# A change to a kernel

A Trainium2 kernel in raw Bass. Each change is traced through the code before it is run; then its result is given, and at the end why.

## The inputs

From the reference program:

~~~python
D_MODEL = 1024
BATCH = 1
SEQ = 2048
DEPTH = 2
DEC_BATCH = 1
DEC_SEQ = 256
PAST_LEN = 128
N_MIXERS = 2
N_ATTN_LAYERS = (DEPTH + 1) // 2
N_FNET_LAYERS = DEPTH // 2
DA_HEADS = 8
DA_HEAD_DIM = D_MODEL // DA_HEADS // 2
DA_V_DIM = 2 * DA_HEAD_DIM
FN_GROUPS = 8
FN_GROUP_DIM = D_MODEL // FN_GROUPS
Q_BLOCK = 128
EPS = 1e-6
SUBLN_EPS = 1e-5
LAMBDA_STD = 0.1
kernel_name = "diffattn_fnet_interleaved_encoder"
_drawn_inputs = setup_inputs
def setup_inputs(seed: int = 0) -> dict:
    key = jax.random.key(seed)
    ks = jax.random.split(key, 16)
    D = D_MODEL
    na, nf = N_ATTN_LAYERS, N_FNET_LAYERS
    nrm = jax.random.normal
    return {
        "x_prompt": nrm(ks[0], (BATCH, SEQ, D), jnp.float32),
        "x_sample": nrm(ks[1], (DEC_BATCH, DEC_SEQ, D), jnp.float32),
        "attn_norm": 1.0 + 0.01 * nrm(ks[2], (na, D), jnp.float32),
        "attn_w_in": nrm(ks[3], (na, D, 4 * D), jnp.float32) * D ** -0.5,
        "attn_lambda_q1": LAMBDA_STD * nrm(ks[4], (na, DA_HEAD_DIM), jnp.float32),
        "attn_lambda_k1": LAMBDA_STD * nrm(ks[5], (na, DA_HEAD_DIM), jnp.float32),
        "attn_lambda_q2": LAMBDA_STD * nrm(ks[6], (na, DA_HEAD_DIM), jnp.float32),
        "attn_lambda_k2": LAMBDA_STD * nrm(ks[7], (na, DA_HEAD_DIM), jnp.float32),
        "attn_subln": 1.0 + 0.01 * nrm(ks[8], (na, DA_V_DIM), jnp.float32),
        "attn_w_out": nrm(ks[9], (na, D, D), jnp.float32) * D ** -0.5,
        "fnet_norm": 1.0 + 0.01 * nrm(ks[10], (nf, D), jnp.float32),
        "fnet_w_in": nrm(ks[11], (nf, D, 2 * D), jnp.float32) * D ** -0.5,
        "fnet_w_out": nrm(ks[12], (nf, D, D), jnp.float32) * D ** -0.5,
        "final_norm": 1.0 + 0.01 * nrm(ks[13], (D,), jnp.float32),
    }
def setup_inputs(seed=0):
    import zlib
    import numpy as np
    out = dict(_drawn_inputs(seed))
    spreads = {}
    factors = {'attn_norm': 5.878,
     'attn_lambda_k1': 3.78,
     'attn_lambda_q2': 3.988,
     'attn_subln': 8.0,
     'fnet_norm': 8.0,
     'final_norm': 5.483}
    for name, (base, spread) in spreads.items():
        noise = np.random.default_rng([zlib.crc32(name.encode()), seed]).standard_normal(out[name].shape)
        drawn = base * np.exp(spread * noise) if base else spread * noise
        out[name] = __import__('jax').numpy.asarray(drawn.astype(out[name].dtype))
    for name, factor in factors.items():
        out[name] = (out[name] * factor).astype(out[name].dtype)
    return out
~~~

## The kernel

This version passes the check below. Parts that the changes do not touch are left out, as marked.

~~~python
import math
from contextlib import ExitStack
import numpy as np
import concourse.bass as bass
from concourse import mybir
F32 = mybir.dt.float32
F32R = mybir.dt.float32r
ALU = mybir.AluOpType
ACT = mybir.ActivationFunctionType
AX_X = mybir.AxisListType.X
P = 128
D = 1024
KB = D // P
S_PROMPT, S_SAMPLE = 2048, 256
T = S_PROMPT + S_SAMPLE
HEADS = 8
HD = 64
GROUP = 512
# ... lines 19 to 26 left out
def wait(eng, sem, value):
    if not (isinstance(value, int) and value <= 0):
        eng.wait_ge(sem, value)
# ... lines 30 to 34 left out
class Memory:
# ... lines 36 to 42 left out
    def ps(self, name, shape, dt=F32):
        return self.stack.enter_context(self.nc.psum_tensor(f"{self.tag}_{name}", shape, dt))
    def sem(self, name):
        self.sems.append(self.nc.alloc_semaphore(f"{self.tag}_{name}"))
# ... lines 47 to 66 left out
def attend_ahead(b, qk_hi, qk_lo, consts):
    S, PAIR = S_PROMPT, 2 * P
    loads = []
    for n in range(2):
        key = qk_hi[HEADS, HD * n:HD * n + HD, 0:S]
        loads += [(b["ka"][0:HD, n], key), (b["ka"][HD:P, n], key)]
    loads.append((b["kb"][0:HD], qk_lo[HEADS, 0:HD, 0:S]))
    loads.append((b["kb"][HD:], consts["position"]))
    hi, lo = (x[0, :, 0:PAIR].rearrange("(n p) t -> p n t", p=HD) for x in (qk_hi, qk_lo))
    loads += [(b["qa"][0:HD], hi), (b["qa"][HD:P], lo), (b["qb"][0:HD], hi)]
    loads += [(b["qb"][HD:, n], consts["penalty"][0, :, 0:PAIR]) for n in range(2)]
# ... lines 78 to 118 left out
def three_pass(pe, out, a_hi, a_lo, b_hi, b_lo, ks, first=True, last=True):
    mm = None
    for n, k in enumerate(ks):
        pe.matmul(out, a_hi(k), b_hi(k), start=first and n == 0, stop=False)
        pe.matmul(out, a_hi(k), b_lo(k), start=False, stop=False)
        mm = pe.matmul(out, a_lo(k), b_hi(k), start=False, stop=last and n == len(ks) - 1)
# ... lines 125 to 131 left out
def project_quads(nc, tag, w_dram, norm_dram, sections, x_cols, copies, arena, ahead):
# ... lines 133 to 138 left out
    SPLITS = sum(n for n, kind, _ in sections if kind == "split") // 2
    with ExitStack() as stack:
# ... lines 141 to 159 left out
        acc = m.ps("acc", [P, 8, GROUP])
# ... lines 161 to 179 left out
        def stored_before(n):
            return 16 * sum(stores(q) for q in range(n % 2, n, 2))
        def splits_before(n):
            return sum(kind_of(q) == "split" for q in range(n))
        def acts_before(n):
            return 4 * sum(kind_of(q) != "plain" for q in range(n))
# ... lines 186 to 195 left out
        for n in range(QUADS):
            for i in range(SETS):
                places += [("squares",) + squares_at(n, i)] if squares_at(n, i) else []
                places.append((n, i))
        place_no = {x: at for at, x in enumerate(places)}
        def bank_of(x):
            return acc[:, place_no[x] % BANKS, :COLS]
# ... lines 203 to 221 left out
        def sums_upto(s):
            return len(SUMMED) * (s // SETS) + sum(i in SUMMED for i in range(s % SETS + 1))
        def w_scratch(s):
            return acc[:, BANKS + s % 2]
# ... lines 226 to 230 left out
        def unit(p, e):
            half, kk = unit_at(p, e)
            return h[:, 2 * kk:2 * kk + 2, half]
# ... lines 234 to 240 left out
        with nc.Block() as block:
# ... lines 242 to 405 left out
            def _(act):
# ... lines 407 to 410 left out
                def weight_high(s):
# ... lines 412 to 421 left out
                    act.activation(wh[:, s % RING], src, ACT.Copy).then_inc(w_hi, 1)
                    wait(act, w_lo, s - 1)
                    act.activation(w_scratch(s).rearrange("p (k n) -> p k n", n=P), src, ACT.Copy).then_inc(w_up, 1)
                def x_high(p, i):
# ... lines 426 to 431 left out
                    act.activation(xh[:, i], x_source(p, i), ACT.Copy).then_inc(x_hi, 1)
# ... lines 433 to 437 left out
                def take(n, i, k):
# ... lines 439 to 441 left out
                    act.activation(tile(n, k), bank(n, i), ACT.Copy).then_inc(copies_out, 1)
                def finish(n, k):
# ... lines 444 to 449 left out
                    else:
                        act.activation(tile_hi(n, k), tile(n, k), ACT.Copy).then_inc(out_hi, 1)
# ... lines 452 to 602 left out
def lambda_load(sp, lam, vectors):
    for n, v in enumerate(vectors):
# ... lines 605 to 618 left out
def attend(nc, qk_hi, qk_lo, v_dram, o_dram, consts, lam_vectors, copies, first, rows, subln, ahead, ahead_branch, ahead_gate):
    S, NB = S_PROMPT, S_PROMPT // P
    PAIR = 2 * P
    NP = NB // 2
    NC = NB // 4
    HALF = 2 * GROUP
    RING = 3
    STEPS = NB + 1
    SAMPLE = NB
    SHORT, T0 = S_SAMPLE, S_PROMPT
    SCORES = 4 * NB + 2
    OUTS = NP + 1
    assert SCORES % RING == 0
    with ExitStack() as stack:
        m = Memory(nc, stack, "pa")
        ka = [first["ka"], m.sb("ka1", [P, 2, S], F32R)]
        kb = [[first["kb"], m.sb("kb01", [HD + ALIBI, S], F32R)],
              [m.sb(f"kb1{n}", [HD + ALIBI, S], F32R) for n in range(2)]]
        qa = [first["qa"], m.sb("qa1", [P, 2, PAIR], F32R)]
        qb = [first["qb"], m.sb("qb1", [HD + ALIBI, 2, PAIR], F32R)]
        diag = [first["diag"], m.sb("diag1", [P, P], F32R)]
        vt = m.sb("vt", [P, T])
        vv = m.sb("vv", [P, NB + 2, P])
        p0 = m.sb("p0", [P, 4, S])
        p1 = m.sb("p1", [P, 2, S])
        wt = m.sb("wt", [P, 2, NB, PAIR])
        o_out = m.sb("o_out", [P, 2, PAIR])
# ... lines 646 to 651 left out
        ident_r = first["ident_r"]
# ... lines 653 to 658 left out
        wt_s = m.sb("wt_s", [P, 2, SHORT])
        o_out_s = m.sb("o_out_s", [P, SHORT])
        max_s = m.sb("max_s", [P, 2, 2])
        neg_s = m.sb("neg_s", [P, 2, 2])
        sum_s = m.sb("sum_s", [P, 2, 2])
        inv_s = m.sb("inv_s", [P, 2, 2])
        ones = m.sb("ones", [P, P])
        sq = m.sb("sq", [P, 2, 2, GROUP])
        row_w = m.sb("row_w", [P, 1])
        eps = m.sb("eps", [P, 1])
        score = m.ps("score", [P, RING, 2, GROUP])
        turned = m.ps("turned", [P, GROUP])
        o_acc = m.ps("o_acc", [P, PAIR])
        consts_in = m.sem("consts_in")
        ahead_in, unit_in, gate_in = m.sem("ahead_in"), m.sem("unit_in"), m.sem("gate_in")
        tail_set, row_set = m.sem("tail_set"), m.sem("row_set")
        squared, summed, rooted = m.sem("squared"), m.sem("summed"), m.sem("rooted")
        inverted, normalised, gated = m.sem("inverted"), m.sem("normalised"), m.sem("gated")
        k_in = [[m.sem(f"k_in{s}{n}") for n in range(2)] for s in range(2)]
        q_in = [m.sem(f"q_in{n}") for n in range(2)]
        sample_in = m.sem("sample_in")
        v_in = m.sem("v_in")
        scores = m.sem("scores")
        halves_max = m.sem("halves_max")
        maxima = m.sem("maxima")
# ... lines 684 to 690 left out
        turned_out = m.sem("turned_out")
        pair_done = m.sem("pair_done")
        o_copied = m.sem("o_copied")
# ... lines 694 to 698 left out
        order = []
        for t in range(STEPS):
            order += [(t, "w", c) for c in range(1 if t == 1 else NC)]
            order += [(t, "v", t - 1)] if 1 <= t <= NC + 1 else []
        UNITS = len(order)
        place = {x: n for n, x in enumerate(order)}
        SKIPPED = NC + 1
        def unit(h, t, kind, c):
# ... lines 707 to 721 stand in the diff
            return isinstance(h, int) and h == HEADS
        def is_last(h):
            return isinstance(h, int) and h == HEADS - 1
        def step_parts(h, q):
            first, scored = is_first(h), not is_past(h)
            return dict(score=scored,
# ... lines 728 to 734 stand in the diff
            with eng.Fori(0, HEADS // 2 - 1) as j:
                for s in range(2):
                    for q in range(STEPS):
                        step(2 * j + 1 + s, 1 - s, q)
            for q in range(STEPS):
                step(HEADS - 1, 1, q)
            for q in range(5):
                step(HEADS, 0, q)
        with nc.Block() as block:
            @block.sync
            def _(sp):
# ... lines 746 to 749 left out
                def load_k(h, hs, n):
                    sp.dma_start(f32(ka[hs][0:HD, n]), row(qk_hi, HEADS + h, HD * n, HD, 0, S)).then_inc(k_in[hs][n], 16)
                    sp.dma_start(f32(ka[hs][HD:P, n]), row(qk_hi, HEADS + h, HD * n, HD, 0, S)).then_inc(k_in[hs][n], 16)
                    sp.dma_start(f32(kb[hs][n][0:HD]), row(qk_lo, HEADS + h, HD * n, HD, 0, S)).then_inc(k_in[hs][n], 16)
                def load_q(h, g):
                    s, t0 = g % 2, g * PAIR
                    sp.dma_start(f32(qa[s][0:HD]), maps(qk_hi, h, t0, PAIR)).then_inc(q_in[s], 16)
                    sp.dma_start(f32(qa[s][HD:P]), maps(qk_lo, h, t0, PAIR)).then_inc(q_in[s], 16)
                    sp.dma_start(f32(qb[s][0:HD]), maps(qk_hi, h, t0, PAIR)).then_inc(q_in[s], 16)
                    for n in range(2):
                        sp.dma_start(f32(qb[s][HD:, n]), row(consts["penalty"], h, 0, ALIBI, t0, PAIR)).then_inc(q_in[s], 16)
# ... lines 761 to 774 left out
                sp.dma_start(ident[:], consts["ident"]).then_inc(consts_in, 16)
                load_v(0)
                for n in range(2):
                    sp.dma_start(f32(kb[1][n][HD:]), consts["position"]).then_inc(consts_in, 16)
                    sp.dma_start(f32(kb_s[HD:, n]), consts["position"][:, 0:SHORT]).then_inc(consts_in, 16)
                def step(h, hs, q):
                    parts = step_parts(h, q)
                    follows = not (isinstance(h, int) and h >= HEADS - 1)
                    if parts["score"] and q % 2 == 0 and q < NB and (q + 2 < NB or follows) and not (is_first(h) and q == 0):
# ... lines 784 to 791 stand in the diff
                        else:
                            sp.dma_start(row(o_dram, h - back, 0, P, T0, SHORT), o_out_s[:]).then_inc(short_stored, 16)
                    if follows and q in (2, 3):
                        if not is_first(h):
                            hold(sp, sp_held, scores, SCORES * h)
                        load_k(h + 1, 1 - hs, q - 2)
                    if follows and q == 6:
                        hold(sp, sp_held, turns, unit(h, NC + 1, "v", NC) + 1)
                        load_v(h + 1)
                    if parts["score"] and q == 7:
                        if not is_first(h):
                            hold(sp, sp_held, scores, SCORES * h)
                        load_sample(h)
                    if is_first(h) and 8 <= q < 8 + len(copies):
                        hold(sp, sp_held, scores, SCORES * h + 4 * q)
                        sp.dma_start(copies[q - 8][0], copies[q - 8][1]).then_inc(copied, 16)
                    if is_last(h) and q == 9:
                        sp.wait_ge(scores, SCORES * (HEADS - 1))
                        sp.wait_ge(o_stored[0], 16 * (NP // 2 * (HEADS - 1) + 1))
# ... lines 811 to 815 left out
                    if is_last(h) and q == NB - 1:
                        sp.wait_ge(scores, SCORES * (HEADS - 1) + 4 * (NB - 2))
                        sp.dma_start(ahead_gate[0], ahead_gate[1]).then_inc(gate_in, 16)
                run(sp, step)
                for s in range(2):
                    sp.wait_ge(o_stored[s], 16 * HEADS * NP // 2)
# ... lines 822 to 825 left out
            def _(pe):
                def score_half(h, hs, q, j):
# ... lines 828 to 830 left out
                    if j == 0 and q % 2 == 0:
                        wait(pe, q_in[s], 96 * (NP // 2 * h + q // 4 + s))
                    if q == 0 and half == 0:
                        done = (1 - hs) * (48, 16)[n]
                        wait(pe, k_in[hs][n], 48 * ((h - hs) // 2 + 1) - done if isinstance(h, int) else 24 * (h - hs + 2) - done)
                    wait(pe, exps, SCORES * h + no - RING + 1)
                    out = score[:, no % RING]
                    for c in range(2):
                        block_no = 2 * half + c
                        cols = slice(block_no * GROUP, (block_no + 1) * GROUP)
                        pe.matmul(out[:, c], qa[s][:, n, at:at + P], ka[hs][:, n, cols], start=True, stop=False)
                        if q // 4 == block_no:
                            k0 = (q % 4) * P
                            pe.matmul(out[:, c, k0:k0 + P], ident_r[:], diag[s][:], start=False, stop=False)
                        mm = pe.matmul(out[:, c], qb[s][:, n, at:at + P], kb[hs][n][:, cols],
                                       start=False, stop=True)
                    mm.then_inc(scores, 1)
                def score_sample(h, n):
                    no = 4 * NB + n
# ... lines 850 to 859 left out
                def turn_weights(h, t, c):
                    b = turned_block(t)
                    if c == 0:
                        pe.wait_ge(weights, STEPS * h + t - 1)
                    if c == 2:
                        pe.wait_ge(weights_rest, NB * h + t - 1 if t >= 2 else NB * h)
                    wait(pe, turned_out, unit(h, t, "w", c))
# ... lines 867 to 870 left out
                        else:
                            src = p0[:, b % 4, (4 * c + x) * P:(4 * c + x + 1) * P]
                        mm = pe.transpose(turned[:, x * P:(x + 1) * P], src, ident[:])
                    mm.then_inc(turns, 1)
                def turn_v(h, t, c):
                    if c == 0:
                        pe.wait_ge(v_in, 16 * (h + 1))
                    wait(pe, turned_out, unit(h, t, "v", c))
                    for x in range(4 if c < NC else 2):
                        k = 4 * c + x
# ... lines 881 to 905 stand in the diff
                        mm = pe.matmul(score[:, n, c], ones[:], sq[:, n, c], start=True, stop=True)
                    mm.then_inc(summed, 1)
                def step(h, hs, q):
                    parts = step_parts(h, q)
                    if is_first(h) and q == 1:
                        pe.wait_ge(consts_in, 80)
                    def half(j):
                        if parts["score"] and q < NB:
                            score_half(h, hs, q, j)
                        elif parts["score"] and j < 2:
                            score_sample(h, j)
                    def turn(c):
                        if parts["weights"] and (q, "w", c) in place:
                            turn_weights(h, q, c)
                    def pair(quarter):
                        if parts["pairs"]:
                            pair_product(h, q, quarter)
                    def turn_value(c):
                        if parts["score"] and (q, "v", c) in place:
                            turn_v(h, q, c)
                    if is_past(h) and q == 0:
                        pe.wait_ge(exps, SCORES * HEADS - 1)
                        sum_squares(1)
                    half(0)
                    half(1)
                    turn(0)
                    pair(0)
                    turn(1)
                    half(2)
                    pair(1)
                    turn(2)
                    half(3)
                    turn(3)
# ... lines 939 to 941 left out
                    if is_last(h) and q == SAMPLE:
                        pe.wait_ge(tail_set, 2)
                        pe.wait_ge(exps, SCORES * h + 4 * NB)
# ... lines 945 to 947 left out
            def _(act):
                lambda_exps(act, lam)
                def take_weights(h, t, c):
                    act.wait_ge(turns, unit(h, t, "w", c) + 1)
                    b = turned_block(t)
                    if b == SAMPLE:
                        act.activation(wt_s[:], turned[:].rearrange("p (k t) -> p k t", k=2), ACT.Copy).then_inc(turned_out, 1)
                        return
                    s, at = (b // 2) % 2, (b % 2) * P
                    act.activation(wt[:, s, 4 * c:4 * c + 4, at:at + P], turned[:].rearrange("p (k t) -> p k t", k=4),
                                   ACT.Copy).then_inc(turned_out, 1)
                def take_v(h, t, c):
                    act.wait_ge(turns, unit(h, t, "v", c) + 1)
                    n = 4 if c < NC else 2
                    act.activation(vv[:, 4 * c:4 * c + n], turned[:, :n * P].rearrange("p (k t) -> p k t", k=n),
                                   ACT.Copy).then_inc(turned_out, 1)
                def exponential(h, q, j):
                    n, half = divmod(j, 2)
                    act.wait_ge(maxima, 2 * (STEPS * h + q) + n + 1)
                    if j == 0 and not (is_first(h) and q < 4):
                        last = unit(h, q - 2, "w", NC - 1) if q >= 4 else unit(h, 0, "w", NC - 1) if q == 3 else \
                            unit(h, NB - 2 + q, "w", NC - 1) - UNITS
                        act.wait_ge(turns, last + 1)
                    if j == 2 and not (is_first(h) and q < 2):
                        act.wait_ge(weights, STEPS * h + q - (1 if q >= 2 else 2))
                    if j == 3 and not (is_first(h) and q < 2):
                        act.wait_ge(weights_rest, NB * h + (q - 1 if q >= 1 else -1))
# ... lines 975 to 979 left out
                def exponential_sample(h, n):
                    act.wait_ge(maxima, 2 * (STEPS * h + SAMPLE) + n + 1)
                    if n == 0 and not is_first(h):
                        act.wait_ge(turns, unit(h, 1, "w", 0) + 1)
                        act.wait_ge(weights, STEPS * h)
                    for b in range(2):
                        e = act.activation(p_s[:, n, b], score[:, (4 * NB + n) % RING, 0, b * SHORT:(b + 1) * SHORT], ACT.Exp,
                                           bias=neg_s[:, n, b:b + 1], scale=SCALE, accum_out=sum_s[:, n, b:b + 1])
                    e.then_inc(exps, 1)
                def step(h, hs, q):
                    parts = step_parts(h, q)
                    def take(c):
                        if parts["weights"] and (q, "w", c) in place:
                            take_weights(h, q, c)
                    def exp(j):
                        if parts["score"] and q < NB:
# ... lines 996 to 1003 stand in the diff
                            act.activation(o_out[:, g % 2], o_acc[:], ACT.Copy).then_inc(o_copied, 1)
# ... lines 1005 to 1010 stand in the diff
                        act.activation(whole(sq[:, n]), whole(score[:, n]), ACT.Sqrt, bias=eps[:, 0:1],
                                       scale=1.0 / P).then_inc(rooted, 1)
# ... lines 1013 to 1022 stand in the diff
                    exp(2)
                    if parts["score"] and (q, "v", q - 1) in place:
                        take_v(h, q, q - 1)
                    exp(3)
                run(act, step)
            @block.vector
            def _(dve):
                lambda_dots(dve, lam)
# ... lines 1031 to 1041 left out
                def maximum_sample(h, n):
                    dve.wait_ge(scores, SCORES * h + 4 * NB + n + 1)
                    dve.tensor_reduce(max_s[:, n], score[:, (4 * NB + n) % RING, 0].rearrange("p (b t) -> p b t", b=2),
                                      AX_X, ALU.max).then_inc(halves_max, 1)
                    dve.wait_ge(halves_max, SCORES * h + 4 * NB + n + 1)
                    dve.tensor_scalar(neg_s[:, n], max_s[:, n], -SCALE, None, ALU.mult).then_inc(maxima, 1)
                def inverse_sums(h, q):
# ... lines 1049 to 1056 left out
                    dve.wait_ge(row_sums, NB * h + q)
                    dve.reciprocal(inv_sum[:, par], row_sum[:, par]).then_inc(inverses, 1)
                def combine(h, q):
                    dve.wait_ge(p1_scaled, STEPS * h + q)
# ... lines 1061 to 1069 left out
                def step(h, hs, q):
                    parts = step_parts(h, q)
# ... lines 1072 to 1075 left out
                    else:
                        if parts["score"]:
                            maximum(h, q, 0)
                        if parts["before"]:
                            inverse_sums(h, q)
                        if parts["score"]:
# ... lines 1082 to 1086 left out
                    if parts["before"]:
# ... lines 1088 to 1103 left out
            def _(pool):
# ... lines 1105 to 1107 left out
                def step(h, hs, q):
                    if not step_parts(h, q)["before"]:
                        return
                    hold(pool, pool_held, inverses, STEPS * h + q)
# ... lines 1112 to 1124 left out
                    hold(pool, pool_rest, p1_rest, NB * h + q)
                    hold(pool, pool_rest, p0_rest, NB * h + q)
# ... lines 1127 to 1138 left out
def project_rows(nc, tag, w_dram, branch, gate, residual, out, ident_dram=None, subln=None, columns=None, column_norm=None, final_norm=None, first=None, branches=1, ahead=(), columns_last=None, branch_last=None):
    HALF_H = KB // 2
    N_UNITS = 2 * N_PAIRS
# ... lines 1142 to 1144 left out
    with ExitStack() as stack:
# ... lines 1146 to 1148 left out
        raw = first["raw"]
        b_more = m.sb("b_more", [P, 2, HALF_H, PAIR_T])
        g_more = m.sb("g_more", [P, 3, HALF_H, PAIR_T])
        b_in = [first["b_in"][:, 0], first["b_in"][:, 1], b_more[:, 0], b_more[:, 1]]
        g_in = [first["g_in"][:], g_more[:, 0], g_more[:, 1], g_more[:, 2]]
# ... lines 1154 to 1157 left out
        acc = m.ps("acc", [P, 2, 2, GROUP])
        if rms:
# ... lines 1160 to 1164 left out
            sums = m.ps("sums", [P, 2, GROUP])
        if columns is not None:
            ident = m.sb("ident", [P, P])
            h_out = m.sb("h_out", [P, 2, KB, PAIR_T])
            turned = m.ps("turned", [P, KB, P])
# ... lines 1170 to 1199 left out
        if branch_last is not None:
            m.sems.append(branch_last)
# ... lines 1202 to 1214 left out
        def part(buffer, n):
            u = n % 2
            return buffer[:, (n // 2) % 2, HALF_H * u:HALF_H * u + HALF_H]
        with nc.Block() as block:
# ... lines 1219 to 1296 left out
            def _(pool):
# ... lines 1298 to 1300 left out
                def gated_unit(n):
# ... lines 1302 to 1310 left out
                    pool.tensor_tensor(part(al, n), g_in[n % SLOTS], f32(part(ah, n)), ALU.subtract).then_inc(a_lo, 1)
# ... lines 1312 to 1328 left out
            def _(pe):
# ... lines 1330 to 1342 left out
                def multiply(t, half, heads=range(KB)):
                    s, at, cols = (t // 2) % 2, slice((t % 2) * P, (t % 2) * P + P), slice(half * GROUP, (half + 1) * GROUP)
                    mm = three_pass(pe, acc[:, t % 2, half], lambda k: ah[:, s, k, at], lambda k: al[:, s, k, at],
                                    lambda k: wh[:, k, cols], lambda k: wl[:, k, cols], heads,
                                    first=heads[0] == 0, last=heads[-1] == KB - 1)
# ... lines 1348 to 1358 left out
                def turn(t):
# ... lines 1360 to 1365 left out
                for n in range(2):
                    pe.matmul(acc[:, 1, 1], zeros[:, :P], zeros, start=True, stop=True)
# ... lines 1368 to 1371 left out
                if columns is not None:
                    turn(0)
                for p in range(2, N_PAIRS + 1):
# ... lines 1375 to 1383 left out
                    if columns is not None:
                        turn(t - 1)
# ... lines 1386 to 1391 left out
                    if columns is not None:
                        turn(t)
                if columns is not None:
                    turn(NT - 1)
            @block.scalar
            def _(act):
# ... lines 1398 to 1406 left out
                def high(n):
                    wait(act, gated, n)
                    wait(act, products, 4 * (n // 2 - 1))
                    act.activation(part(ah, n), g_in[n % SLOTS], ACT.Copy).then_inc(a_hi, 1)
# ... lines 1411 to 1419 left out
                def scale_rows(t):
                    if columns is not None:
                        act.wait_ge(row_inv, t + 1)
                        act.activation(row_out[:, t % 2], x1[:, t % SLOTS], ACT.Copy,
                                       scale=rstd[:, t % 2:t % 2 + 1]).then_inc(rows_done, 1)
                def weight(k):
                    wait(act, weights_in[k % SLOTS], 16 * (k // SLOTS))
                    act.activation(wh[:, k], raw[:, k % SLOTS], ACT.Copy).then_inc(w_hi, 1)
# ... lines 1428 to 1478 left out
            def _(dve):
# ... lines 1480 to 1497 left out
                def add(t, half):
# ... lines 1499 to 1502 left out
                    dve.tensor_tensor(rows, acc[:, t % 2, half], rows, ALU.add).then_inc(added, 1)
# ... lines 1504 to 1548 left out
                for p in range(2, N_PAIRS + 1):
                    t = 2 * p - 2
                    late = rms and 2 * p + 1 < N_UNITS
                    ahead = rms and 2 * p + 3 < N_UNITS
                    add(t - 1, 1)
                    if late:
                        head_inverse(2 * p + 1, 0)
                    row_inverse(t - 1)
                    if late:
# ... lines 1558 to 1585 left out
def project_gate(nc, tag, w_dram, h_dram, dest, first, ahead, h_last):
    RAW, STAGES = 3, 4
    with ExitStack() as stack:
# ... lines 1589 to 1591 left out
        raw = first["raw"]
        h_in = [first["h_in"], m.sb("h_in1", [P, KB, GATE_T])]
# ... lines 1594 to 1596 left out
        acc = m.ps("acc", [P, KB, GROUP])
        raw_in = [m.sem(f"raw_in{s}") for s in range(RAW)]
        m.sems.append(h_last)
# ... lines 1600 to 1604 left out
        products, taken = m.sem("products"), m.sem("taken")
# ... lines 1606 to 1611 left out
        with nc.Block() as block:
            @block.sync
            def _(sp):
# ... lines 1615 to 1626 left out
                for g in range(N_GATE):
                    for b in range(KB):
                        unit = KB * g + b
                        sp.wait_ge(taken, unit + 1)
# ... lines 1631 to 1653 left out
            def _(pe):
                def multiply(g, b, ks):
                    s, cols = g % 2, slice(b * P, (b + 1) * P)
                    mm = three_pass(pe, acc[:, b, :GATE_T], lambda k: wh[:, k, cols], lambda k: wl[:, k, cols],
                                    lambda k: xh[:, s, k], lambda k: xl[:, s, k], ks, first=ks[0] == 0, last=ks[-1] == KB - 1)
# ... lines 1659 to 1661 left out
                for n in range(3):
                    pe.matmul(acc[:, KB - 1, :GATE_T], stage[:, 0, :P], stage[:, 0], start=True, stop=True)
# ... lines 1664 to 1668 left out
                for g in range(1, N_GATE):
                    pe.wait_ge(half_lo, 2 * g)
                    for b in range(KB):
                        pe.wait_ge(taken, KB * (g - 1) + b + 1)
                        multiply(g, b, range(KB))
            @block.scalar
            def _(act):
                def high(g, u):
                    act.wait_ge(group_in[g % 2], 16 * ((g + 1) // 2))
                    wait(act, products, KB * (g - 1))
                    act.activation(halves(xh, g, u), halves_in(g, u), ACT.Copy).then_inc(half_hi, 1)
                def gate(unit):
                    act.wait_ge(products, unit + 1)
                    wait(act, stored[unit % STAGES], 16 * (unit // STAGES))
                    act.activation(stage[:, unit % STAGES], acc[:, unit % KB, :GATE_T], ACT.Silu).then_inc(taken, 1)
                for k in range(KB):
                    act.activation(xh[:, 0, k], h_in[0][:, k], ACT.Copy).then_inc(slab_hi, 1)
                    wait(act, raw_in[k % RAW], 16 * (k // RAW))
                    act.activation(wh[:, k], raw[:, k % RAW], ACT.Copy).then_inc(w_hi, 1)
# ... lines 1688 to 1706 left out
def fourier_order():
    low = np.arange(HD)
    high = np.concatenate([[HD], np.arange(P - 1, HD, -1)])
    return np.concatenate([P * np.array([g, g + 1])[:, None] + part for g in range(0, HEADS, 2)
                           for part in (low, high)]).reshape(-1)
def fourier_constants():
    c = np.arange(P)
    turn = 2 * np.pi * np.outer(c, c) / P
    out = {}
    halves = [np.cos(turn)[:, :HD + 1], np.sin(turn)[:, :HD], np.zeros((P, 1))]
    out["chan"] = np.concatenate(halves, 1).astype(np.float32)
    S, H = S_PROMPT, S_PROMPT // 4
# ... lines 1719 to 1733 left out
    S = S_SAMPLE
    t = np.arange(S)
    turn = 2 * np.pi * np.outer(t, t) / S
    out["short"] = np.stack(round12(np.stack([np.cos(turn), -np.sin(turn)]) / math.sqrt(S * P)))
    return {k: np.ascontiguousarray(v) for k, v in out.items()}
# ... lines 1739 to 1742 left out
def fourier_layer(nc, h_dram, w_dram, f_dram, consts, first, rows, ahead, ahead_gate, ahead_branch, f_last):
    S, H, TB = S_PROMPT, S_PROMPT // 4, S_PROMPT // 4 // P
    RING = 3
    N_PREP = HEADS
    with ExitStack() as stack:
# ... lines 1748 to 1752 left out
        slices, chan = first["slices"], first["chan"]
        ring_at = (nc.sbuf_base + 31) // 32 * 32
        ring01 = m.sb("ring01", [P, 2, 2, KB, P], F32R)
        ring = [ring01[:, 0], ring01[:, 1], first["ring"][:]]
# ... lines 1757 to 1766 left out
        ps = m.ps("ps", [P, 8, GROUP])
# ... lines 1768 to 1787 left out
        def time_table(part, kind):
            tile = (wc if kind < 2 else ws)[:, part].rearrange("p k c -> p (k c)")[:, :2 * TB * H]
# ... lines 1790 to 1799 left out
        units = [("short", part, s) for s in range(2) for part in ("cos", "sin")]
# ... lines 1801 to 1805 left out
        unit_no = {u: n for n, u in enumerate(units)}
# ... lines 1807 to 1809 left out
        ring_no = {u: n for n, u in enumerate(ring_users)}
        def banks(unit):
            slot = unit_no[unit] % RING
            return ps[:, 2 * slot:2 * slot + 2]
# ... lines 1814 to 1836 left out
        def ring_tile(user, part):
            return ring[ring_no[user] % RING][:, part]
# ... lines 1839 to 1843 left out
        for n, (phase, j) in enumerate(fold_order):
            loads += 0 if n == TB else 4
            mixes += 4 if j == 0 else 2
            loaded_by.append(16 * loads)
            mixed_by.append(mixes)
        with nc.Block() as block:
            @block.sync
            def _(sp):
# ... lines 1852 to 1862 left out
                for part in range(2):
                    sp.dma_start(f32(short[:, part]),
                                 consts["short"][part].rearrange("n (b p) k -> p n b k", p=P)).then_inc(short_in, 16)
# ... lines 1866 to 1895 left out
                for n in range(TB + 1, 2 * TB):
                    load_fold(n)
                    if n == TB + 2:
                        sp.wait_ge(products, unit_no[("middle",)] + 1)
                        for part in range(2):
                            for kind in range(2):
                                sp.dma_start(f32(time_table(part, kind)),
                                             consts["time"][part, kind].rearrange("(b p) k -> p b k", p=P)).then_inc(tables_in, 16)
                sp.wait_ge(products, unit_no[("tile",) + sin_tiles[-1]] + 1)
                for part in range(2):
                    for kind in range(2, 4):
                        sp.dma_start(f32(time_table(part, kind)),
                                     consts["time"][part, kind].rearrange("(b p) k -> p b k", p=P)).then_inc(tables_in, 16)
# ... lines 1909 to 1938 left out
            def _(pe):
                def prepare(g):
# ... lines 1941 to 1943 left out
                    for k in range(KB):
                        out = ps[:, 4 * (g % 2) + k // 2, (P + 2) * (k % 2):(P + 2) * (k % 2 + 1)]
# ... lines 1946 to 2061 left out
            def _(act):
                def weights(g):
# ... lines 2064 to 2068 left out
                    act.activation(cos[:, :, :, at:at + HD], src[:, :, :, 0:HD], ACT.Copy).then_inc(w_hi, 1)
                    act.activation(cos[:, :, :, mid:mid + 1], src[:, :, :, HD:HD + 1], ACT.Copy).then_inc(w_hi, 1)
                    act.activation(sin[:, :, :, HD * g:HD * g + HD], src[:, :, :, HD + 1:P + 1], ACT.Copy).then_inc(w_hi, 1)
                def short_high(s):
# ... lines 2073 to 2075 left out
                    act.activation(ring_tile(user, 0), slices[:, s, :, 0:P], ACT.Copy).then_inc(tile_hi, 1)
                def high(kind, j):
# ... lines 2078 to 2082 left out
                    act.activation(ring_tile(user, 0), mix[:, 2 + kind % 2], ACT.Copy).then_inc(tile_hi, 1)
                def rows(unit):
# ... lines 2085 to 2099 left out
                    act.activation(dst, src, ACT.Copy).then_inc(out_hi, 1)
                def short_cos(q):
                    act.wait_ge(short_done, q + 1)
                    act.activation(short_rows[:, q, 0], ps[:, 6 + q % 2, 0:S_SAMPLE], ACT.Copy).then_inc(evens, 1)
# ... lines 2104 to 2114 left out
                for j in range(1, TB):
# ... lines 2116 to 2119 left out
                    if j == 1:
# ... lines 2121 to 2123 left out
                        act.activation(short_nyq[0:HEADS], ps[0:HEADS, 6, 0:S_SAMPLE], ACT.Copy).then_inc(short_nyq_taken, 1)
                act.wait_ge(middles, 1)
                act.activation(middle_r[:, 0], middle[:, 0], ACT.Copy).then_inc(middle_hi, 1)
# ... lines 2127 to 2140 left out
                for n in range(2):
                    act.activation(nyq_rows[:, n:S // 2:2], out[0:HEADS, n], ACT.Copy).then_inc(nyq_copied, 1)
                    act.activation(nyq_rows[:, S - 2 + n:S // 2:-2], out[0:HEADS, n, 1 - n:], ACT.Copy).then_inc(nyq_copied, 1)
                act.activation(nyq_rows[:, S // 2:S // 2 + 1], ps[0:HEADS, 7, 2 * PAIRS:2 * PAIRS + 1], ACT.Copy).then_inc(nyq_copied, 1)
                act.wait_ge(ends_summed, 1)
                act.activation(ends[:], ps[:, 6, 0:2 * PAIRS], ACT.Copy).then_inc(ends_copied, 1)
                act.wait_ge(ends_copied, 1)
                def take_even(q):
                    act.wait_ge(products, unit_no[("even", q)] + 1)
                    act.activation(cos_sums[:, q], banks(("even", q)), ACT.Copy).then_inc(x_copied, 1)
                def turn_rows(q):
# ... lines 2152 to 2157 left out
                    act.activation(low_tile(q)[:, S // 2:S // 2 + 1], ends[:, 2 * q:2 * q + 1], ACT.Copy).then_inc(f_ends, 1)
                    wait(act, high_stored[q % 2], 32 * (q // 2))
                    act.wait_ge(f_done, 4 * q + 4)
                    act.activation(high_tile(q)[:, S // 2:S // 2 + 1], ends[:, 2 * q:2 * q + 1], ACT.Copy).then_inc(f_ends, 1)
                    act.activation(high_tile(q)[:, 1:S // 2], low_tile(q)[:, S - 1:S // 2:-1], ACT.Copy).then_inc(f_turned, 1)
                    act.activation(high_tile(q)[:, S - 1:S // 2:-1], low_tile(q)[:, 1:S // 2], ACT.Copy).then_inc(f_turned, 1)
                    act.activation(high_tile(q)[:, 0:1], low_tile(q)[:, 0:1], ACT.Copy).then_inc(f_turned, 1)
# ... lines 2165 to 2167 left out
            def _(dve):
# ... lines 2169 to 2203 left out
                def fold_tiles(n):
                    phase, j = fold_order[n]
                    cos = phase == "cos"
                    near, far, first, second = (mix[:, x] for x in range(4))
# ... lines 2208 to 2211 left out
                    dve.tensor_tensor(first, near, far, own).then_inc(folded, 1)
# ... lines 2213 to 2319 left out
        return nc.dram_tensor(name, shape, F32, kind="Internal").ap()
# ... lines 2321 to 2356 left out
        return nc.dram_tensor(name, a.shape, mybir.dt.from_np(a.dtype), kind="ExternalInput").ap()
# ... lines 2358 to 2378 left out
~~~

## The check

Each version is built for the chip and then run in the instruction-level simulator with its race detector on. The run must end, and the outputs must be finite and agree with the reference within bounds. A version can fail by a data race, a semaphore race, a deadlock, NaN or inf, wrong values, a read of memory that it has not written, or a refusal by the build. The simulator fills memory that was never written with NaN and refuses most reads of bytes that still belong to an earlier tile.

## Change 1, to the kernel above

~~~diff
--- before.py
+++ after.py
@@ -707,15 +707,28 @@
             return UNITS * h + place[(t, kind, c)] - SKIPPED
         def turned_block(t):
             return (t - 2) % STEPS
-        def product_at(q):
-            if q == 0:
-                return NP - 2, 1, 1
-            if q in (1, 2):
-                return NP - 1, q - 1, 1
-            if q == 3:
-                return NP, 0, 1
-            return (q - 4) // 2, q % 2, 0
-        OUT_AT = {1: (NP - 2, 1), 3: (NP - 1, 1), 4: (NP, 1), **{2 * g + 6: (g, 0) for g in range(NP - 2)}}
+        QUARTERS = {4: (2, 2, 2, 1), 5: (2, 2, 2, 1), 6: (2, 2, 2, 2), 7: (2, 2, 2, 1), 8: (3, 2, 2, 1), 9: (2, 2, 2, 1),
+                    10: (2, 2, 2, 2), 11: (2, 2, 2, 2), 12: (2, 2, 2, 2), 13: (2, 2, 2, 2), 14: (2, 2, 2, 2), 15: (2, 2, 2, 1),
+                    16: (3, 2, 3, 3), 0: (2, 2, 2, 2), 1: (2, 2, 2, 2), 2: (2, 2, 1, 1), 3: (2, 2, 1, 1)}
+        BLOCKS = {q: sum(sizes) for q, sizes in QUARTERS.items()}
+        stream = [(g, k) for g in range(NP) for k in range(NB)] + [(NP, 0), (NP, 1)]
+        products_of, out_of, copied_at, begun = {}, {}, {}, 0
+        for q, n in BLOCKS.items():
+            taken = [(g, k, 1 if q < 4 else 0) for g, k in stream[begun:begun + n]]
+            begun += n
+            sizes = QUARTERS[q]
+            assert sum(sizes) == n
+            products_of[q] = [taken[sum(sizes[:x]):sum(sizes[:x + 1])] for x in range(4)]
+            for x, part in enumerate(products_of[q]):
+                for g, k, back in part:
+                    if k == (1 if g == NP else NB - 1):
+                        assert (g, k, back) == part[-1] and x != 2
+                        copied_at[(q, x) if x < 3 else (q + 1, None)] = g, back
+                        out_of.setdefault((q + 1) % STEPS, []).append((g, 1 if (q + 1) % STEPS <= 4 else 0))
+        assert begun == len(stream)
+        def last_turn(g, c):
+            turn = ((2 * g + 3) % STEPS, "w", c)
+            return max(turn, (1 + c, "v", c), key=lambda x: place[x]) if g == 0 else turn
         def is_first(h):
             return isinstance(h, int) and h == 0
         def is_past(h):
@@ -728,7 +741,7 @@
                         before=not (first and q == 0) and (scored or q < 1),
                         weights=not (first and q < 2) and (scored or q < 2),
                         pairs=not (first and q < 4) and (scored or q < 4),
-                        out=q in OUT_AT and not (first and q < 6) and (scored or q < 5))
+                        out=q in out_of and not (first and q < 6) and (scored or q < 5))
         def run(eng, step):
             for q in range(STEPS):
                 step(0, 0, q)
@@ -784,8 +797,7 @@
                         hold(sp, sp_held, scores, SCORES * h + 4 * q)
                         nxt = q // 2 + 1
                         load_q(h, nxt) if nxt < NP else load_q(h + 1, 0)
-                    if parts["out"]:
-                        g, back = OUT_AT[q]
+                    for g, back in out_of[q] if parts["out"] else ():
                         hold(sp, sp_held, o_copied, OUTS * (h - back) + g + 1)
                         if g < NP:
                             sp.dma_start(row(o_dram, h - back, 0, P, g * PAIR, PAIR), o_out[:, g % 2]).then_inc(o_stored[g % 2], 16)
@@ -881,25 +893,22 @@
                         mm = pe.transpose(turned[:, x * P:(x + 1) * P], vt[:, k * P:(k + 1) * P], ident[:])
                     mm.then_inc(turns, 1)
                 def pair_product(h, q, quarter):
-                    g, part, back = product_at(q)
-                    if g == NP:
-                        if quarter == 0:
-                            pe.wait_ge(turned_out, unit(h, 1, "w", 0) + 1)
+                    for g, k, back in products_of[q][quarter]:
+                        acc = o_acc[:]
+                        if k == 0:
                             wait(pe, o_copied, OUTS * (h - back) + g)
-                            for k in range(2):
-                                mm = pe.matmul(o_acc[:], vv[:, NB + k], wt_s[:, k], start=k == 0, stop=k == 1)
+                        if g == NP:
+                            if k == 0:
+                                pe.wait_ge(turned_out, unit(h, 1, "w", 0) + 1)
+                            mm = pe.matmul(acc, vv[:, NB + k], wt_s[:, k], start=k == 0, stop=k == 1)
+                        else:
+                            if k % 4 == 0:
+                                t, kind, c = last_turn(g, k // 4)
+                                late = back and 2 * g + 3 < STEPS
+                                pe.wait_ge(turned_out, unit(h, t, kind, c) + 1 - (UNITS if late else 0))
+                            mm = pe.matmul(acc, vv[:, k], wt[:, g % 2, k], start=k == 0, stop=k == NB - 1)
+                        if k == (1 if g == NP else NB - 1):
                             mm.then_inc(pair_done, 1)
-                        return
-                    k0 = 8 * part + 2 * quarter
-                    if k0 == 0:
-                        pe.wait_ge(turned_out, unit(h, q - 1, "w", NC - 1) + 1)
-                        wait(pe, o_copied, OUTS * (h - back) + g)
-                    if k0 == 8 and q == 5:
-                        pe.wait_ge(turned_out, unit(h, NC, "v", NC - 1) + 1)
-                    for k in range(k0, k0 + 2):
-                        mm = pe.matmul(o_acc[:], vv[:, k], wt[:, g % 2, k], start=k == 0, stop=k == NB - 1)
-                    if k0 == NB - 2:
-                        mm.then_inc(pair_done, 1)
                 def sum_squares(n):
                     pe.wait_ge(squared, n + 1)
                     for c in range(2):
@@ -996,8 +1005,12 @@
                             exponential(h, q, j)
                         elif parts["score"] and j < 2:
                             exponential_sample(h, j)
-                    if parts["out"]:
-                        g, back = OUT_AT[q]
+                    def copy_out(x):
+                        if (q, x) not in copied_at:
+                            return
+                        g, back = copied_at[(q, x)]
+                        if is_first(h) and back or is_past(h) and not back:
+                            return
                         act.wait_ge(pair_done, OUTS * (h - back) + g + 1)
                         if g < NP:
                             wait(act, o_stored[g % 2], 16 * (NP // 2 * (h - back) + g // 2))
@@ -1005,6 +1018,7 @@
                         else:
                             wait(act, short_stored, 16 * (h - back))
                             act.activation(o_out_s[:], o_acc[:], ACT.Copy).then_inc(o_copied, 1)
+                    copy_out(None)
                     def unit_root(n):
                         act.wait_ge(tail_set, 2)
                         act.wait_ge(summed, n + 1)
@@ -1013,10 +1027,12 @@
                     take(0)
                     if is_past(h) and q == 0:
                         unit_root(0)
+                    copy_out(0)
                     take(1)
                     if is_past(h) and q == 0:
                         unit_root(1)
                     exp(0)
+                    copy_out(1)
                     take(2)
                     exp(1)
                     take(3)
~~~

### Trace

1. Hunks in order.
 - Hunk 1 replaces `product_at` and `OUT_AT` with the tables `QUARTERS`, `BLOCKS`, `products_of`, `copied_at`, `out_of`, plus `last_turn`.
 - Hunk 2 changes the `out=` flag to `q in out_of`.
 - Hunk 3 makes the sync queue loop over `out_of[q]` for stores from `o_out` and `o_out_s`, on `o_copied`, `o_stored` and `short_stored`.
 - Hunk 4 rewrites `pair_product`: PSUM `o_acc`, reads of `vv`, `wt`, `wt_s`, waits on `turned_out` and `o_copied`, increment of `pair_done`.
 - Hunks 5 to 7 turn the scalar copy of `o_acc` into `copy_out(x)`, called at the step start, after `take(0)`, and after `exp(0)`.

2. Do the build asserts hold? NP = 8 and NB = 16, so `stream` has 8*16+2 = 130 entries. The step totals from q=4 are 7,7,8,7,8,7,8,8,8,8,8,7,11, then 8,8,6,6 for q=0..3, which sum to 130.
 Starts: q4 0, q5 7, q6 14, q7 22, q8 29, q9 37, q10 44, q11 52, q12 60, q13 68, q14 76, q15 84, q16 91, q0 102, q1 110, q2 118, q3 124.
 Final products: g0 is 15 (q6, x0), g1 is 31 (q8, x0 = 29..31), g2 is 47 (q10, x1), g3 63 (q12, x1), g4 79 (q14, x1), g5 95 (q16, x1 = 94,95), g6 111 (q1, x0), g7 127 (q3, x1), g8 129 (q3, x3).
 Each is last in its part and none has x = 2, so every assert passes.

3. The derived tables: `copied_at` holds (6,0), (8,0), (10,1), (12,1), (14,1), (16,1) with back 0, then (1,0), (3,1), (4,None) with back 1. `out_of` holds 7:g0, 9:g1, 11:g2, 13:g3, 15:g4, 0:g5 back 1, 2:g6 back 1, 4:g7 and g8 back 1. Stores come one step after their copy, except g8, which is copied at the start of step 4 and stored in it.

4. First and past heads. For h=0, pairs start at q=4, copies with back are skipped by `is_first(h) and back`, and `out` is off below q=6; the first store is q=7. For h=8 the steps are q=0..4: pairs run for q<4, copies g6, g7, g8 run at q=1, 3, 4, and stores run at 0, 2, 4 since `q < 5`. Nine copies per head match `OUTS = NP + 1`.

5. Does each product wait for its weights? The transposes of pair g are t=2g+2 and 2g+3, and the wait at `k % 4 == 0` uses the latter's group c. g1 starts in q6 x1 and needs t=5; g5 starts in q14 x2 and needs t=13; g6 starts in q16 x2 and needs t=15. These are earlier steps.
 g6 k=8 is stream 104, in q0 with back 1: `late` is true because 15 < 17, so UNITS is subtracted and the count is that of the previous head. g7 uses t=17%17=0 of the current h, with no subtraction. Both are right.

6. And for `vv`, the first time? For g0, `last_turn` takes the later of (3,"w",c) and (1+c,"v",c). c=2 gives (3,"v",2), c=3 gives (4,"v",3). k=12 runs at q5 x2, after the scalar queue's `take_v` of step 4. For head 0, place of (1,"v",0) is 5 and SKIPPED is 5, so the unit is 0. Written before read.

7. Is `wt` overwritten while still needed? Slot g%2 is rewritten from t=2g+6. `take_weights` waits on `turns`, and the Trainium skill's TensorE page states that matmuls start and complete in program order, so a product issued before the transpose has finished its read.
 q6: k=14,15 go in pair(0), before turn(3). q8: k=13..15 in pair(0). q10, q12, q14: k=12..15 in pair(0) and pair(1), both before turn(3). q16: k=11,12,13 in pair(0), before turn(2), which replaces 8..11; k=14,15 in pair(1), before turn(3).
 g6 ends in q1 and slot 0 is rewritten at t=2; g7 ends in q3 and slot 1 is rewritten at t=4. `wt_s` is read in q3 and next written at t=1. All clear.

8. Is `vv` overwritten by the next head too early? v0 replaces blocks 0..3 in step 1, v1 4..7 in step 2, v2 8..11 in step 3, v3 12..15 in step 4, v4 16,17 in step 5.
 Old reads of g7: q1 x1 k=0,1; x2 k=2,3; x3 k=4,5; q2 k=6,7 | 8,9 | 10 | 11; q3 k=12,13 | 14,15 and then blocks 16 and 17. The v1, v2, v3 and v4 replacements all come after their readers.
 The v0 replacement needs pair(2) of q1 issued before `turn_value`. That order stands in lines 939 to 941, which are left out; the printed queue shows pairs set between transposes, and nothing printed puts `turn_value` ahead of pair(2). This stays the one open point.

9. `o_acc`: the k=0 product waits `o_copied` at OUTS*(h-back)+g and starts with `start=True`; the copy waits `pair_done`, raised by the last matmul. So PE and the scalar engine never meet in the bank, and other accumulation groups are in `score` and `turned`, which are separate tensors.

10. Deadlock? q6: PE runs turn(0), pair(0) (ends g0), turn(1), half(2), pair(1), which waits for the g0 copy. The scalar queue runs `take(0)`, `copy_out(0)`, needing only turn(0) and pair(0). half(2) needs exps 4q, all of the previous step.
 q10: the copy after `exp(0)` waits pair(1), issued before turn(2); exp(0) needs only halves 0 and 1. pair(2) then waits for that copy, before which the scalar queue asks nothing of pair(2). q3: x2 waits for the g7 copy, same shape. q4: `copy_out(None)` waits pair(3) of q3, whose predecessors are served by the scalar step 3. No cycle.

11. `o_out` slots: copy g2 at step 10 waits the g0 store (sync step 7); g7 at step 3 waits the g5 store at step 0; next head g0 at step 6 waits the g6 store at step 2; g1 at step 8 waits the g7 store at step 4. The sync queue's other holds up to there are on already issued scores. At q=9 of the last head, `16 * (NP // 2 * (HEADS - 1) + 1)` asks for g0, stored at step 7, and satisfied.

12. The riskiest new access is the q1 x2 read of `vv` blocks 2 and 3, next to the v0 replacement; `mm.then_inc(turns, 1)` in `turn_v` with in-order PE closes it if pair(2) is issued first, as the spread of pairs among turns suggests. Table counts, waits, slots and copy positions all close on printed lines, so the forecast is a pass.

Verdict before the run: it passes the check (chance of passing: 80 in 100).

### Result

The version passed the check. It also gave the right result on a Trainium2 chip.

## Why change 1 passed

A near version failed with a data race:

~~~text
PsumBankConflict: PSUM bank conflict (core 0): Activation READ(pa_o_acc) and the earlier PE WRITE(pa_o_acc) both use PSUM bank 7, partitions 0-31, and nothing orders them: the earlier instruction is PE instruction #4298 and engine Activation is only synchronized with PE instructions through #4294.
Prior Instruction I-12593 :  PE Matmult out=[dt.float32@pa_o_acc_set+256:[[512, 128], [1, 256]]] in=[dt.float32@pa_wt_set+5376:[[8192, 128], [1, 256]], dt.float32@pa_vv_set+640:[[2304, 128], [1, 128]]] start_tensor_calc=False stop_tensor_calc=False tile_size=(128, 128) tile_position=(0, 0) 
[cut]
~~~

From that version to this one (the hunks that bear on the fault; 4 others are left out):

~~~diff
--- before.py
+++ after.py
@@ -669,5 +669,5 @@
         score = m.ps("score", [P, RING, 2, GROUP])
         turned = m.ps("turned", [P, GROUP])
-        o_acc = m.ps("o_acc", [P, 2, PAIR])
+        o_acc = m.ps("o_acc", [P, PAIR])
         consts_in = m.sem("consts_in")
         ahead_in, unit_in, gate_in = m.sem("ahead_in"), m.sem("unit_in"), m.sem("gate_in")
@@ -886,9 +893,9 @@
                         mm = pe.transpose(turned[:, x * P:(x + 1) * P], vt[:, k * P:(k + 1) * P], ident[:])
                     mm.then_inc(turns, 1)
-                def pair_product(h, hs, q, quarter):
+                def pair_product(h, q, quarter):
                     for g, k, back in products_of[q][quarter]:
-                        acc = o_acc[:, (hs + back + g) % 2]
+                        acc = o_acc[:]
                         if k == 0:
-                            wait(pe, o_copied, OUTS * (h - back) + g - 1)
+                            wait(pe, o_copied, OUTS * (h - back) + g)
                         if g == NP:
                             if k == 0:
@@ -1001,13 +1006,18 @@
                         elif parts["score"] and j < 2:
                             exponential_sample(h, j)
-                    for g, back in out_of[q] if parts["out"] else ():
-                        acc = o_acc[:, (hs + back + g) % 2]
+                    def copy_out(x):
+                        if (q, x) not in copied_at:
+                            return
+                        g, back = copied_at[(q, x)]
+                        if is_first(h) and back or is_past(h) and not back:
+                            return
                         act.wait_ge(pair_done, OUTS * (h - back) + g + 1)
                         if g < NP:
                             wait(act, o_stored[g % 2], 16 * (NP // 2 * (h - back) + g // 2))
-                            act.activation(o_out[:, g % 2], acc, ACT.Copy).then_inc(o_copied, 1)
+                            act.activation(o_out[:, g % 2], o_acc[:], ACT.Copy).then_inc(o_copied, 1)
                         else:
                             wait(act, short_stored, 16 * (h - back))
-                            act.activation(o_out_s[:], acc, ACT.Copy).then_inc(o_copied, 1)
+                            act.activation(o_out_s[:], o_acc[:], ACT.Copy).then_inc(o_copied, 1)
+                    copy_out(None)
                     def unit_root(n):
                         act.wait_ge(tail_set, 2)
~~~

The easiest place to break is `o_acc`, which PE accumulates into and ScalarE copies out. Now the `k == 0` product waits `o_copied` at `OUTS * (h - back) + g`, so all earlier copies are finished. `copy_out` waits `pair_done` at `+ g + 1`, which the last matmul of that group increments. The two engines therefore alternate on the bank.

The near version declared `[P, 2, PAIR]`, two 1 KiB halves filling one 2 KiB bank, and waited only for `g - 1`, so the matmuls of pair g+1 could run while ScalarE copied g. The message shows this: a PE write at `pa_o_acc_set+256`, the second half, in bank 7 against an Activation read. The operands `wt_set+5376` (slot 1, 1280/256 = 5) and `vv_set+640` (640/128 = 5) make it block k=5 of an odd pair. Activation was synchronised only through #4294, the write was #4298. That the read took the first half is likely; the message does not give its offset.

The rule is from the Trainium skill's PSUM page and the message: two engines may not access one bank and quadrant together, disjoint columns included.

Moving the copies into the step keeps the tighter wait free of a cycle: a pair ends at quarter 0, 1 or 3, and its `copy_out` is placed before ScalarE needs anything later from PE.

The trace in hindsight. The forecast was right. Step 9 decided it: `o_copied` at `g` and `pair_done` at `g + 1` close the bank, which is where the near version broke; step 10 shows that the tight wait makes no cycle. The block starts, quarter positions, units and slots recount correctly. One remark in step 11 is false, though its conclusion stands.

Step 8 rested on the left-out order of `pair(2)` and `turn_value`, as it said; the pass shows no race there in the simulator. Step 10's "exps 4q" rests on the left-out definition of `no`. Step 11 says that the sync queue's other holds are on already issued scores, but the printed hold at `q == 6` is on `turns`. It asks for the last transposes of `vt` from step `NC + 1`, which is step 5, so it closes no cycle.

To carry over. When a PSUM accumulator is shared by a matmul stream and a copy on another engine, count banks and quadrants rather than columns: two column halves of one bank in the same quadrants are no double buffer, so with them the previous group's copy and the next group's matmuls must be ordered, as here by making the next group's first matmul wait for the previous copy. Then check that the copy is issued early enough for that wait not to close a cycle.
